# A change to a kernel

A Trainium2 kernel in Tile. Each change is traced through the code before it is run; then its result is given, and at the end why.

## The inputs

From the reference program:

~~~python
D_MODEL = 1024
BATCH = 1
SEQ = 512
DEPTH = 1
HG_WIDTH = D_MODEL // 2
HG_HEAD_DIM = 128
HG_HEADS = HG_WIDTH // HG_HEAD_DIM
ML_WIDTH = D_MODEL - HG_WIDTH
ML_V_DIM = 128
ML_HEADS = ML_WIDTH // ML_V_DIM
ML_QK_DIM = ML_V_DIM // 2
D_MIX = HG_WIDTH + ML_WIDTH
CONV_WIDTH = 4
D_FF = 2816
CHUNK = 64
EPS = 1e-6
SPLIT_SIZES = (HG_WIDTH, HG_WIDTH, HG_WIDTH, HG_WIDTH,
               ML_HEADS * ML_QK_DIM, ML_HEADS * ML_QK_DIM,
               ML_WIDTH, ML_WIDTH,
               ML_HEADS, ML_HEADS)
D_IN = 4 * HG_WIDTH + 2 * ML_HEADS * ML_QK_DIM + 2 * ML_WIDTH + 2 * ML_HEADS
kernel_name = "hymba_hgrn2_mlstm_macaron_sandwich"
_drawn_inputs = setup_inputs
def setup_inputs(seed: int = 0) -> dict:
    key = jax.random.key(seed)
    ks = jax.random.split(key, 16)
    nrm = jax.random.normal
    gate_bias = jnp.concatenate([
        0.1 * nrm(ks[8], (DEPTH, ML_HEADS)),
        jnp.linspace(3.0, 6.0, ML_HEADS)[None, :] + 0.1 * nrm(ks[9], (DEPTH, ML_HEADS))], axis=-1)
    return {
        "x": nrm(ks[0], (BATCH, SEQ, D_MODEL), jnp.float32),
        "norm_pre": 1.0 + 0.05 * nrm(ks[1], (DEPTH, 3, D_MODEL)),
        "norm_post": 1.0 + 0.05 * nrm(ks[2], (DEPTH, 3, D_MODEL)),
        "ffn1_w_in": nrm(ks[3], (DEPTH, D_MODEL, 2 * D_FF)) * D_MODEL ** -0.5,
        "ffn1_w_out": nrm(ks[4], (DEPTH, D_FF, D_MODEL)) * D_FF ** -0.5,
        "w_mix_in": nrm(ks[5], (DEPTH, D_MODEL, D_IN)) * D_MODEL ** -0.5,
        "conv_w": nrm(ks[6], (DEPTH, CONV_WIDTH, 2 * ML_HEADS * ML_QK_DIM)) * CONV_WIDTH ** -0.5,
        "conv_b": 0.02 * nrm(ks[7], (DEPTH, 2 * ML_HEADS * ML_QK_DIM)),
        "mlstm_gate_bias": gate_bias,
        "hgrn_lb_logits": 0.5 * nrm(ks[10], (DEPTH + 1, HG_WIDTH)),
        "hgrn_norm": 1.0 + 0.05 * nrm(ks[11], (DEPTH, HG_WIDTH)),
        "mlstm_norm": 1.0 + 0.05 * nrm(ks[12], (DEPTH, ML_WIDTH)),
        "w_mix_out": nrm(ks[13], (DEPTH, D_MIX, D_MODEL)) * D_MIX ** -0.5,
        "ffn2_w_in": nrm(ks[14], (DEPTH, D_MODEL, 2 * D_FF)) * D_MODEL ** -0.5,
        "ffn2_w_out": nrm(ks[15], (DEPTH, D_FF, D_MODEL)) * D_FF ** -0.5,
    }
def setup_inputs(seed=0):
    import zlib
    import numpy as np
    out = dict(_drawn_inputs(seed))
    spreads = {}
    factors = {'conv_b': 4.876}
    for name, (base, spread) in spreads.items():
        noise = np.random.default_rng([zlib.crc32(name.encode()), seed]).standard_normal(out[name].shape)
        drawn = base * np.exp(spread * noise) if base else spread * noise
        out[name] = __import__('jax').numpy.asarray(drawn.astype(out[name].dtype))
    for name, factor in factors.items():
        out[name] = (out[name] * factor).astype(out[name].dtype)
    return out
~~~

## The kernel

This version passes the check below. Parts that the changes do not touch are left out, as marked.

~~~python
from collections import deque
from contextlib import ExitStack, contextmanager
import concourse.bass as bass
import concourse.tile as tile
from concourse import mybir
from concourse.masks import make_identity
F32 = mybir.dt.float32
F32R = mybir.dt.float32r
AF = mybir.ActivationFunctionType
ALU = mybir.AluOpType
PSUM = bass.MemoryType.PSUM
P = 128
T = 512
D = 1024
FF = 2816
NT = T // P
ND = D // P
NF = FF // P
EPS = 1e-6
RAW, WBUF, PAD, LATE, NEXT, FRONT, STEP = 3, 4, 128, 112, 64, 96, 16
PAIRS = NF // 2
HALF = T // 2
KH = ND // 2
QUARTER = 256
FILL = (6, 5, 2, 2)
NH = 4
W = 512
HQ, HF, HI, HG, MQ, MV, MO, MG = 0, 512, 1024, 1536, 2048, 2560, 3072, 3584
LEVELS = (1, 64, 32, 16, 8, 4, 2)
TINY = 1e-37
I32 = mybir.dt.int32
# ... lines 32 to 68 left out
AGAIN, ROWS = (10,), (18, 19, 20, 21)
# ... lines 70 to 78 left out
    def __init__(self, key, loads, rows=None, adds=(), dst=None, sums=False):
        self.key, self.loads, self.rows, self.adds, self.dst, self.sums = key, loads, rows, adds, dst, sums
        self.reads = {key, *(k for pair in adds for k in pair)}
class Layer:
    def __init__(self, ctx, tc, aps):
# ... lines 84 to 87 left out
        self.cp, self.wp, self.sp, self.psp = pool("cp"), pool("wp"), pool("sp"), pool("psp", space=PSUM)
# ... lines 89 to 95 left out
        xq = {n: self.cp.tile([P, 2 * D + 2 * STEP * (n == 0)], F32R, name=f"xq{n}") for n in (1, 2, 3, 0)}
        self.xt = [xq[n] for n in range(4)]
        self.xq = [t[:, : 2 * D].rearrange("p (b k t) -> p b k t", b=2, k=KH) for t in self.xt]
        x0 = self.xt[0].rearrange("p (b x) -> p b x", b=2)[:, :, :D].rearrange("p b (k t) -> p b k t", k=KH)
        self.xh = [x0, *self.xq[1:]]
# ... lines 101 to 106 left out
    def nm(self, s):
        self.uid += 1
        return f"{s}_{self.uid}"
    def ps(self):
        return self.psp.tile([P, 512], F32, tag="ps", bufs=8, name=self.nm("ps"))
# ... lines 112 to 138 left out
    def mm3(self, ps, sh, sl, mh, ml, start, stop, **kw):
        mm = self.nc.tensor.matmul
        mm(ps, sh, mh, start=start, stop=False, **kw)
        mm(ps, sh, ml, start=False, stop=False, **kw)
        mm(ps, sl, mh, start=False, stop=stop, **kw)
    def xop(self, k, part, t0, t1):
        q = self.xq[2 * (t0 // HALF) + k // KH]
        return q[:, part, k % KH, t0 % HALF : (t1 - 1) % HALF + 1]
    def weights(self, items):
# ... lines 148 to 154 left out
        order = []
# ... lines 156 to 199 left out
    def split(self):
# ... lines 201 to 215 left out
        hi, lo = self.both(w)
        if it.sums:
            raw, hi, lo = (self.flat(v)[:, QUARTER:] for v in (raw, hi, lo))
        self.ready.append((w, it.dst is not None))
        rows = it.rows
# ... lines 221 to 232 left out
        with self.behind(*self.hold):
            for out, other in it.adds:
                o, c = self.raw[out], self.raw[other]
                late = out[1] >= (HEAD if out[0] == "f1" else 1)
                added = (nc.vector if late else nc.gpsimd).tensor_tensor(o, o, c, op=ALU.add)
# ... lines 238 to 242 left out
    def flat(self, v):
        return v.rearrange("p a b -> p (a b)")
# ... lines 245 to 278 left out
    def two(self, dst, i, src):
        v = slice((i % 2) * P, (i % 2 + 1) * P)
        self.nc.scalar.copy(dst[:, 0, :, v], src)
        self.low = self.nc.vector.tensor_tensor(dst[:, 1, :, v], src, dst[:, 0, :, v].bitcast(F32), op=ALU.subtract)
    def to_t(self, i, src, halves=(0, 1)):
# ... lines 284 to 296 left out
    def sums(self, i, src):
# ... lines 298 to 301 left out
        hi = lambda dst, src: nc.scalar.copy(dst[0][:, :, v], src)
# ... lines 303 to 306 left out
        a21, two = self.left["e1"], self.left["e2"]
# ... lines 308 to 357 left out
    def pre(self, i, g, turned=False):
# ... lines 359 to 362 left out
    def root(self, i, turned=False):
# ... lines 364 to 378 left out
        for ps, v in pieces:
# ... lines 380 to 383 left out
    def post1(self, i, y, parts, rms, pieces, g, out=None):
        nc = self.nc
        for ps, v in pieces:
# ... lines 387 to 392 left out
        turned, added = out is None and i == NT - 1, None
        for h, v in (late, (0, y)) if turned else ((0, y), late):
            x = self.xs[:, i, 512 * h : 512 * h + 512]
            with self.behind(*[added] * (turned and added is not None)):
                added = nc.vector.scalar_tensor_tensor(x, v, r, x, op0=ALU.mult, op1=ALU.add)
# ... lines 398 to 404 left out
    def last(self, mm, ys, pieces, g, after, trans, head, out=lambda i: ()):
# ... lines 406 to 429 left out
        (w, ps), (a, b) = self.head[t], ((0, 0), (0, 1), (1, 0))[m]
# ... lines 431 to 453 left out
    def open_ffn(self, ctx, second=False):
# ... lines 455 to 461 left out
        xq = [self.both(x) for x in self.xh]
        self.stay = [self.place(t, NEXT) for t in sq]
        self.left = {"p1": xq[0], "p2": xq[1], "p4": xq[3], "p5": xq[2], "p6": self.sq[0], "p7": self.sq[2], "p3": self.sq[1]}
# ... lines 465 to 469 left out
        w, left = self.held.pop("c" + p[1]) if p[0] == "e" else self.pull(feed), self.left[p]
# ... lines 471 to 475 left out
        ps = self.bank[into, t] = self.bank.get((into, t)) or self.ps()
# ... lines 477 to 584 left out
    def start(self, gpre):
        nc = self.nc
        odd = self.hf[:, 16:18, :].rearrange("p a t -> p (a t)")
# ... lines 588 to 616 left out
        step = lambda *gs: [next(g) for g in gs]
# ... lines 618 to 717 left out
        self.nc.vector.tensor_tensor(lo, src, hi.bitcast(F32), op=ALU.subtract)
    def h_tile(self, k2, dst=None):
        hi, lo = dst or self.s_place()
# ... lines 721 to 723 left out
    def h_quarters(self, k2, n=None):
        src = self.by_chunk(k2)
        once = lambda pool, tag, bufs, o: pool.tile([P, D], F32R, tag=tag, bufs=bufs, name=self.nm("once"))[:, o:]
        if n is not None:
            parts = self.x_place(n)
        else:
            places = [(self.wp, "raw", RAW, P - 2 * STEP), (self.cp, "gpre", 1, STEP // 2)]
# ... lines 731 to 737 left out
    def h_sums(self, k2, stay):
        a = self.by_chunk(k2)
        f = self.hf[:, 2 * k2 : 2 * k2 + 2, :]
        if not stay:
            f = self.sp.tile([P, 2, T], F32, tag="xn", bufs=1, name=self.nm("hsum"))
        v = f.rearrange("p k (c u t) -> p k u c t", u=2, t=P)
        tt = lambda out, x, y, op: self.nc.vector.tensor_tensor(out, x, y, op=op)
        tt(v[:, 0, 0], a[:, 0, 1], a[:, 0, 0], ALU.subtract)
        tt(v[:, 1, 0], v[:, 0, 0], a[:, 1, 0], ALU.add)
        tt(v[:, :, 1], a[:, :, 1], v[:, 1:2, 0].broadcast_to([P, 2, 2, P]), ALU.subtract)
# ... lines 748 to 753 left out
    def sums_ahead(self, f, h, k2, early=False):
# ... lines 755 to 761 left out
        yield
        for a, b, v in ((0, 2, q[:, 0, :1].broadcast_to([P, 2, QUARTER])), (2, 3, to[:, :1]), (3, 4, to[:, 2:3])):
            with self.behind(*([self.selected] if f == "f2" else [])):
                nc.gpsimd.dma_start(to[:, a:b], v, accum_op=ALU.add)
            yield
# ... lines 767 to 772 left out
    def make_sums(self):
# ... lines 774 to 777 left out
        self.making = [g for g in self.making if next(g, self) is not self]
    def ffn_out(self, gpost_row, scale, after, trans, head):
# ... lines 780 to 782 left out
        OF, QF, LF = OUT[f], QUARTERED[f], LAST[f]
# ... lines 784 to 806 left out
        def plain(C, w, h, i, v, begin):
            hi, lo = ([t[:, kk * 512 : (kk + 1) * 512] if len(t.shape) == 2 else t[:, kk] for kk in range(2)] for t in h)
            c = i // 2
            out = C[i % 2][v][:, QUARTER * c : QUARTER * (c + 1)]
            for kk in range(2):
                for n, (a, b) in enumerate(((hi, 0), (hi, 1), (lo, 0))):
                    mm(
                        out, a[kk][:, i * P : (i + 1) * P], w[:, b, kk, QUARTER * v : QUARTER * (v + 1)],
                        start=begin and c == kk == n == 0, stop=kk == 1 and n == 2, skip_group_check=True,
                    )
        def product(ps, A, B, begin):
            for c in range(2):
                for n, (a, b) in enumerate(((0, 0), (0, 1), (1, 0))):
# ... lines 820 to 840 left out
        def common(M, t):
            p1, q, x, y = t
            nc.scalar.copy(p1, M["p1"])
            tt(q, M["p5"], p1, ALU.subtract)
            tt(q, M["p6"], q, ALU.add)
            tt(x, q, M["p7"], ALU.subtract)
            tt(y, M["p5"], x, ALU.subtract)
            return {(1, 1): p1, (1, 0): q, (0, 0): x, (0, 1): y}
        def add(C, T, u):
            for v in range(2):
                tt(C[u][v], C[u][v], T[u, v], ALU.add)
        def pieces(C, i):
            c = slice(QUARTER * (i // 2), QUARTER * (i // 2 + 1))
            return [(C[i % 2][v][:, c], slice(QUARTER * v, QUARTER * (v + 1))) for v in range(2)]
        with self.behind(*([self.loaded] if self.second else [])):
            g = self.gain("gpost", gpost_row)
# ... lines 857 to 859 left out
        for half in range(2):
            C = [[self.ps() for _ in range(2)] for _ in range(2)]
            M, T, left = None, None, len(QF[half])
            for m, k2 in enumerate(OF[half][: PAIRS - LF * half]):
                more(n + 2)
                h, sums = made.popleft()
                if sums:
                    begin = M is None
                    if begin:
                        M = {p: self.ps() for p in ("p1", "p5", "p7", "p6")}
                    quartered(C, M, h, sums, begin, half and OF[1][m : m + 2] == list(TWICE)[::-1])
                    left -= 1
                    if left == 0:
                        T = common(M, [self.hf[:, j, :] for j in ROWS] if half else [self.st("c") for _ in range(4)])
                else:
                    w = self.pull()
                    more(len(seq) if half and m == PAIRS - LF - 1 else n + 3)
                    for i in (0, 2, 1, 3):
                        for v in range(2):
                            plain(C, w, h, i, v, m == 0)
                        if i > 1 and T and m == PAIRS - 1:
                            add(C, T, i % 2)
# ... lines 882 to 893 left out
        for k2 in OF[1][-LF:]:
# ... lines 895 to 900 left out
        add(C, T, 1)
        def chunk(i):
            vn = [(v, n) for v in range(2) for n in range(LF)]
            if i == 0:
                vn.sort(key=lambda f: f[1])
            for v, n in vn:
                plain(C, ws[n], hs[n], i, v, False)
                if v and i == NT - 1:
                    self.drop(ws[n])
                if v and n == LF - 1 and i == 0:
                    add(C, T, 0)
                if n == LF - 1:
                    yield 2 - v
        self.last(chunk, ys, lambda i: pieces(C, i), g, after, trans, head, lambda i: (self.hf[:, 4 + i, :],))
        self.holes()
    def fill(self, n):
        for _ in range(n):
            while self.jobs:
                try:
                    next(self.jobs[0])
                    break
                except StopIteration:
                    self.jobs.popleft()
    def until(self, name):
        while name not in self.got:
            self.fill(1)
    def job_f(self, name, then):
        w, ps = self.pull(), self.ps()
        if name in ("conv0", "conv1", "conv2", "conv3"):
            self.make_sums()
        for k in range(ND):
            self.in_k(ps, w, k, [(0, HALF), (HALF, T)])
            if k < ND - 1:
                yield
        self.drop(w)
# ... lines 936 to 945 stand in the diff
            if name in ("hi", "mv"):
# ... lines 947 to 953 stand in the diff
                    self.drop(w)
                if k2 == ND // 2 - 1:
                    then(i, acc[i])
                    if i == NT - 1:
                        self.got.add(name)
                yield
    def mix_items(self):
        w, wo = self.w_mix_in[0], self.w_mix_out[0]
        made = []
        def item(src, a, b, rows=None):
            key = ("mix", len(made))
            made.append(Item(key, [Load(key, src, a, b)], rows))
        def f(c0):
            for n in range(4):
                item(w[:, c0 + n * P : c0 + (n + 1) * P].rearrange("(k p) f -> p k f", p=P), ND, P)
# ... lines 969 to 977 left out
    def ffn_items(self, name, w_in, w_out):
# ... lines 979 to 994 left out
        def load(t, r, group=None, once=None):
            even = (SEQ.index(t) if second else t) % 2 == 0 and r != "c" if once is None else once in (5, 6, 9)
# ... lines 997 to 1000 left out
            key = (name, t, r) if once is None else (name, t, r, once)
            return Load(key, src, KH, 2 * P, *ring, 8, group)
        if second:
            once = [pt for pt in HEADS2 if pt[1] in ONCE]
            own = {pt: [load(pt[1], place[pt[0]], None if n in (7, 8) else name, n)] for n, pt in enumerate(once)}
            for t in SEQ:
                own[SUMS[t][0]] = own.get(SUMS[t][0], []) + [load(t, r) for r in "abdc"]
            for n, (p, t) in enumerate(ORDER2):
# ... lines 1009 to 1032 left out
    def lower_bound(self):
        nc, mc = self.nc, self.cp
# ... lines 1035 to 1038 left out
        nc.vector.tensor_tensor(e0, l0, mx, op=ALU.subtract)
        nc.vector.tensor_tensor(e1, l1, mx, op=ALU.subtract)
        nc.scalar.activation(e0, e0, AF.Exp)
        nc.scalar.activation(e1, e1, AF.Exp)
# ... lines 1043 to 1048 left out
    def small_params(self):
        nc = self.nc
        mc = self.cp
# ... lines 1052 to 1057 left out
        ):
            nc.sync.dma_start(self.prm[:, c : c + w.shape[1]], w)
        self.gb = mc.tile([36, 1], F32, name="gb")
        with self.behind(self.pow):
            nc.gpsimd.memset(self.gb, 0.0)
        bias = self.mlstm_gate_bias[0].rearrange("(g h) -> g h", g=2)
        for g in range(2):
            nc.sync.dma_start(self.gb[32 * g : 32 * g + 4, :], bias[g].rearrange("(h o) -> h o", o=1))
        self.tiny = mc.tile([P, 1], F32, name="tiny")
        self.one = mc.tile([P, 1], F32, name="one")
        with self.behind(self.pow):
            nc.gpsimd.memset(self.tiny, TINY)
# ... lines 1070 to 1088 stand in the diff
        nc.gpsimd.memset(self.sel.bitcast(I32), 0)
        for n in range(6):
            pat = [[0, 2], [0, 64]] if n < 4 else [[-1, 2], [0, 64]]
            base = -n if n < 4 else -2 * (n - 4)
            nc.gpsimd.affine_select(
                sel[:, n], sel[:, n], pattern=pat, compare_op=ALU.is_equal, fill=0.0, base=base, channel_multiplier=1
            )
        for r in (0, 32):
            self.selected = nc.gpsimd.tensor_copy(self.sel[r : r + 4], sel.rearrange("p n a b -> p n (a b)"))
    def forget_gates(self, mb):
        nc = self.nc
        self.kk, self.G = [], []
        fs = []
        for p in range(2):
            f = (self.sp, mb)[p].tile([P, 2, T], F32, tag=("xn", "tmp")[p], bufs=1, name=self.nm("f"))
# ... lines 1104 to 1110 left out
        self.fill(4)
        for p, f in enumerate(fs):
# ... lines 1113 to 1117 left out
            kk = mb.tile([P, 2, T], F32, tag="kk", bufs=2, name=self.nm("kk"))
            nc.vector.tensor_scalar(kk, f, -1.0, 1.0, op0=ALU.mult, op1=ALU.add)
            nc.scalar.activation(f, f, AF.Ln)
            self.kk.append(kk)
            self.fill(4)
        for p, f in enumerate(fs):
            G = mb.tile([P, 2, T], F32, tag="G", bufs=2, name=self.nm("G"))
            for a in range(2):
                for c in range(NT):
                    s = slice(c * P, (c + 1) * P)
                    nc.vector.tensor_tensor_scan(G[:, a, s], self.one.broadcast_to([P, P]), f[:, a, s], 0.0, op0=ALU.mult, op1=ALU.add)
            self.G.append(G)
            self.fill(4)
    def st(self, name, n=512):
        return self.sp.tile([P, n], F32, tag="st", bufs=4, name=self.nm(name))
    def hgrn_decays(self, p):
        nc = self.nc
        G, H = self.G[p], self.kk[p]
        nc.scalar.activation(H, H, AF.Ln, bias=self.tiny)
        nc.vector.tensor_tensor(H, G, H, op=ALU.subtract)
        chunks = lambda t: t.rearrange("p a (c t) -> p (a c) t", c=NT)
        end = chunks(G)[:, :, P - 1 : P]
        eg = self.eend[:, 8 * p : 8 * p + 8]
        nc.scalar.activation(eg.rearrange("p (n o) -> p n o", o=1), end, AF.Exp)
        nc.scalar.activation(
            self.qd[:, 2 * p : 2 * p + 2, :].rearrange("p a (c t) -> p a c t", c=3),
# ... lines 1144 to 1150 stand in the diff
        nc = self.nc
        qd = self.qd[:, 2 * p : 2 * p + 2, :]
        nc.vector.tensor_tensor(qd, self.q[p][:, :, P:], qd, op=ALU.mult)
        for a in range(2):
            pt = self.ps()
# ... lines 1156 to 1179 stand in the diff
        nc.vector.tensor_tensor(qe3, qe3, blk(q)[:, :, 1, :], op=ALU.mult)
        if c == 1:
            nc.vector.tensor_tensor(qe3, qe3, blk(kk)[:, :, 0, :], op=ALU.mult)
        yield
        sc = self.ps()
# ... lines 1185 to 1199 stand in the diff
        N = len(L)
        next(L[0])
        next(L[0])
        self.hgrn_diag(p)
        self.fill(per // 2)
        next(L[0])
        d = self.hgrn_decays(p)
        self.fill(per // 2)
        next(L[1])
        next(L[0])
        self.fill(per)
        for n in range(1, N, 2):
# ... lines 1212 to 1217 left out
                next(L[n - 1])
            next(L[n + 1])
            self.fill(2 * per)
            next(L[n])
            next(L[n + 1])
            if n == 1:
                self.hgrn_edges(p, d)
                then()
        next(L[N - 2])
# ... lines 1227 to 1240 stand in the diff
        banks = [self.ps() for _ in range(NT - 1)]
        for c, ps in enumerate(banks):
            for h in range(NH):
                nc.tensor.matmul(
                    ps[:, h * P : (h + 1) * P], self.kdt[:, h, c * P : (c + 1) * P], self.vh[:, c, h, :], start=True, stop=True
                )
        for c, ps in enumerate(banks):
            if c == 0:
                nc.vector.tensor_copy(self.S[:, :, 0, :], ps.rearrange("p (h v) -> p h v", h=NH))
            else:
                for h in range(NH):
# ... lines 1252 to 1255 left out
            self.fill(2)
    def gate_weights(self, mc, mb):
        nc = self.nc
        raw = mb.tile([P, ND, 8], F32, name="graw")
        nc.sync.dma_start(raw, self.w_mix_in[0][:, MG : MG + 8].rearrange("(k p) f -> p k f", p=P))
        self.gw = mb.tile([P, ND, 100], F32R, name="gw")
        nc.gpsimd.memset(self.gw.bitcast(I32), 0)
        for g in range(2):
            hi, lo = (self.gw[:, :, c0 + 32 * g : c0 + 32 * g + 4] for c0 in (0, 64))
            r = raw[:, :, 4 * g : 4 * g + 4]
            nc.gpsimd.tensor_copy(hi, r)
            nc.gpsimd.tensor_tensor(lo, r, hi.bitcast(F32), op=ALU.subtract)
    def job_rows(self):
        ps = self.ps()[:100]
        self.make_sums()
        for k in range(ND):
            for n in range(2):
                for m in range(2):
                    v = slice(HALF * m, HALF * (m + 1))
                    self.nc.tensor.matmul(
                        ps[:, v], self.gw[:, k, :], self.xop(k, n, HALF * m, HALF * (m + 1)),
                        start=k + n + m == 0, stop=k == ND - 1 and n == 1, skip_group_check=True,
                    )
            if k % 2 == 1 and k < ND - 1:
                yield
        self.z = self.mb.tile([36, 2, T], F32, tag="tmp", bufs=1, name="z")
        self.nc.scalar.copy(self.z[:, 1], ps[64:100])
        self.nc.vector.scalar_tensor_tensor(self.z[:, 0], ps[0:36], self.gb, self.z[:, 1], op0=ALU.add, op1=ALU.add)
        self.got.add("rows")
        yield
    def gate_rows(self, mc):
# ... lines 1287 to 1289 left out
        t = self.sp.tile([P, T], F32, tag="junk", bufs=1, name="rowt")
        M, B = t[0:4], t[32:36]
        nc.vector.scalar_tensor_tensor(lf, x, -1.0, x, op0=ALU.mult, op1=ALU.min)
        nc.scalar.activation(lf, lf, AF.Exp)
        nc.scalar.activation(lf, lf, AF.Ln, bias=1.0)
        self.fill(3)
        nc.vector.scalar_tensor_tensor(lf, x, 0.0, lf, op0=ALU.min, op1=ALU.subtract)
        nc.vector.tensor_tensor_scan(B, self.one[32:36].broadcast_to([4, T]), lf, 0.0, op0=ALU.mult, op1=ALU.add)
        nc.vector.tensor_copy(b, B)
        nc.vector.tensor_tensor(i, i, b, op=ALU.subtract)
        nc.vector.tensor_tensor_scan(M, i, i, 0.0, op0=ALU.max, op1=ALU.max)
        self.fill(3)
        nm = mc.tile([36, T], F32R, name="nm2")
        nc.gpsimd.memset(nm.bitcast(I32), 0)
        nc.vector.tensor_scalar(nm[0:4], M, -1.0, None, op0=ALU.mult)
        nc.vector.scalar_tensor_tensor(nm[32:36], M, -1.0, nm[0:4].bitcast(F32), op0=ALU.mult, op1=ALU.subtract)
        self.nm2 = nm
        nc.vector.tensor_tensor(b, b, M, op=ALU.add)
        nc.scalar.activation(b, b, AF.Exp, scale=-1.0)
        self.fill(1)
        def by_tokens():
            pt = self.ps()
            for c in range(NT):
                s = slice(c * P, (c + 1) * P)
                nc.tensor.transpose(pt[:, 4 * c : 4 * c + 4], i[:, s], self.ident[:4, :4])
                nc.tensor.transpose(pt[:, 16 + 4 * c : 20 + 4 * c], b[:, s], self.ident[:4, :4])
            self.aT = mc.tile([P, NT, NH], F32, name="aT")
            self.emT = mc.tile([P, NT, NH], F32, name="emT")
            nc.vector.tensor_copy(self.aT, pt[:, 0:16].rearrange("p (c h) -> p c h", c=NT))
            nc.vector.tensor_copy(self.emT, pt[:, 16:32].rearrange("p (c h) -> p c h", c=NT))
        return by_tokens
    def neg_m(self, n):
        ps = self.ps()
        mm = self.nc.tensor.matmul
        mm(ps, self.sel[:, n, :], self.nm2, start=True, stop=True)
        return ps
    def conv(self, n, ps):
# ... lines 1327 to 1332 stand in the diff
        for j in range(3):
            s = 3 - j
            nc.vector.scalar_tensor_tensor(y[:, s:], x[:, : T - s], tap(j), y[:, s:], op0=ALU.mult, op1=ALU.add)
    def mlstm_head(self, h):
        nc = self.nc
        nm = self.neg_m(h)
        nm4 = nm.rearrange("p (c t) -> p c t", c=NT)
        e = self.st("e")
        e4 = e.rearrange("p (c t) -> p c t", c=NT)
        nc.vector.tensor_tensor(e4, nm4, self.aT[:, :, h : h + 1].broadcast_to([P, NT, P]), op=ALU.add)
        nc.vector.tensor_copy(self.nend[:, h, :].rearrange("p (c o) -> p c o", o=1), nm4[:, :, P - 1 : P])
        nc.vector.tensor_scalar(e, e, 0.0, None, op0=ALU.min)
        nc.scalar.activation(e, e, AF.Exp)
        nc.gpsimd.affine_select(
            e4, e4, pattern=[[0, NT], [1, P]], compare_op=ALU.is_ge, fill=0.0, base=0, channel_multiplier=-1
        )
        yield
        o = 64 * (h % 2)
        sc = self.ps()
        for c in range(NT):
            s = slice(c * P, (c + 1) * P)
            nc.tensor.matmul(sc[:, s], self.qk[o : o + 64, 2 + h // 2, s], self.qk[o : o + 64, h // 2, s], start=True, stop=True)
            yield
        nc.vector.scalar_tensor_tensor(self.pT[:, h, :], sc, 0.125, e, op0=ALU.mult, op1=ALU.mult)
        yield
    def mlstm_scores(self, mc):
        nc = self.nc
        self.nend = mc.tile([P, NH, NT], F32, name="nend")
        self.pT = mc.tile([P, NH, T], F32, name="pT")
        H = [self.mlstm_head(h) for h in range(NH)]
        next(H[0])
        next(H[1])
        for h in range(0, NH, 2):
            self.fill(3)
            for g in H[h + 2 : h + 4]:
                next(g)
            self.fill(3)
            for _ in range(NT + 1):
                next(H[h])
                next(H[h + 1])
        w = mc.tile([P, NT, NH], F32, name="w")
        nc.vector.tensor_tensor(w, self.aT, self.nend.rearrange("p h c -> p c h"), op=ALU.add)
        nc.scalar.activation(w, w, AF.Exp)
# ... lines 1376 to 1380 left out
        for p in range(2):
            nm = self.neg_m(4 + p)
            ns = self.st("ns")
            nc.scalar.copy(ns, nm)
            n4 = ns.rearrange("p (c t) -> p c t", c=NT)
            d = self.st("dq", 3 * P)
            nc.vector.tensor_tensor(
                d.rearrange("p (c t) -> p c t", c=3), n4[:, 1:, :], n4[:, :3, P - 1 : P].broadcast_to([P, 3, P]), op=ALU.subtract
            )
            nc.scalar.activation(d, d, AF.Exp)
            dc = self.col(2)
            nc.vector.tensor_tensor(
                dc.rearrange("p (c o) -> p c o", o=1), n4[:, 1:3, P - 1 : P], n4[:, 0:2, P - 1 : P], op=ALU.subtract
            )
            nc.scalar.activation(dc, dc, AF.Exp)
# ... lines 1396 to 1401 left out
            nc.vector.tensor_tensor(
                self.kw[:, p].rearrange("p c (a d) -> p (c a) d", a=2),
                pt[:, : 3 * P].rearrange("p (n d) -> p n d", d=64),
                wp[:, :, None].broadcast_to([P, 6, 64]),
# ... lines 1406 to 1408 left out
            self.fill(3)
        banks = {}
        for c in range(3):
            for p in range(2):
                if c < 2:
                    for at in ((0, p), (1, p)) if c == 0 else ((2, p),):
                        ps = banks[at] = self.ps()
                        nc.tensor.matmul(
                            ps[:, :258], self.kw[:, p, at[0], :],
                            self.vm[:, at[0], 2 * p : 2 * p + 2, :].rearrange("p a v -> p (a v)"), start=True, stop=True,
                        )
            for p in range(2):
                ps = banks[c, p]
                for a in range(2):
                    r = slice(64 * a, 64 * a + 64)
                    v = slice(129 * a, 129 * a + 129)
# ... lines 1425 to 1430 left out
            self.fill(2)
    def hgrn_values(self, c):
        nc = self.nc
        ph = self.ps()
        for h in range(NH):
            o = ph[:, h * P : (h + 1) * P]
            nc.tensor.matmul(o, self.sT[:, 4 * h + c, :], self.vh[:, c, h, :], start=True, stop=c == 0)
            if c:
                nc.tensor.matmul(o, self.qd[:, h, (c - 1) * P : c * P], self.S[:, h, c - 1, :], start=False, stop=True)
        sq = self.sp.tile([P, 512], F32, tag="junk", bufs=1, name=self.nm("sq"))
        nc.scalar.activation(sq, ph, AF.Square)
        yield
# ... lines 1443 to 1445 left out
        yield
        y = self.y[:, c, :W]
        for h in range(NH):
            v = slice(h * P, (h + 1) * P)
            nc.vector.scalar_tensor_tensor(y[:, v], ph[:, v], f[:, h : h + 1], y[:, v], op0=ALU.mult, op1=ALU.mult)
        yield
    def mlstm_values(self, c):
        nc = self.nc
        s = slice(c * P, (c + 1) * P)
        pm = []
        for p in range(2):
# ... lines 1457 to 1459 left out
            for a in range(2):
                o = ps[:, 129 * a : 129 * a + 129]
                nc.tensor.matmul(o, self.pT[:, 2 * p + a, s], self.vm[:, c, 2 * p + a, :], start=c == 0, stop=c == 0 or a == 1)
            pm.append(ps[:, :258].rearrange("p (a v) -> p a v", a=2))
        sq = self.sp.tile([P, 512], F32, tag="junk", bufs=1, name=self.nm("sq"))
# ... lines 1465 to 1467 left out
        yield
# ... lines 1469 to 1478 left out
        yield
        for p in range(2):
            nc.vector.tensor_tensor(
                self.y[:, c, W + 256 * p : W + 256 * p + 256].rearrange("p (a v) -> p a v", a=2),
                pm[p][:, :, :P],
                f[:, 2 * p : 2 * p + 2].rearrange("p (a o) -> p a o", o=1).broadcast_to([P, 2, P]),
                op=ALU.mult,
            )
        yield
    def chunks(self, make, n):
        G = [make(c) for c in range(NT)]
        for s in range(NT + 2):
            for back in (2, 1, 0):
                if 0 <= s - back < NT:
                    next(G[s - back])
            self.fill(n)
    def mixer(self):
        nc, tc = self.nc, self.tc
        self.got, self.jobs = set(), deque()
        self.sums_due("f2", AHEAD, EARLY)
        with tc.tile_pool(name="ma", bufs=1) as ma:
            self.vh = ma.tile([P, NT, NH, P], F32, name="vh")
            self.vm = ma.tile([P, NT, NH, 129], F32, name="vm")
            self.qk = ma.tile([P, NT, T], F32, name="qk")
            self.sT = ma.tile([P, 16, P], F32, name="sT")
            self.qd = ma.tile([P, NH, 3 * P], F32, name="qd")
            self.kdt = ma.tile([P, NH, 3 * P], F32, name="kdt")
            self.S = self.kdt.rearrange("p h (c v) -> p h c v", v=P)
# ... lines 1507 to 1529 stand in the diff
                    nc.gpsimd.memset(self.vm[:, :, :, P : P + 1], 1.0)
                self.until("hq3")
                for n in range(NH):
                    nc.scalar.activation(self.q[n // 2][:, n % 2], qps[n], AF.Silu)
                self.hgrn_levels(0, kes, FILL[0])
                self.until("rows")
                nc.scalar.activation(self.qk, self.qk, AF.Silu)
                self.hgrn_levels(1, kes, FILL[1], self.gate_rows(ma))
            with tc.tile_pool(name="mc", bufs=1) as mc:
                self.y = mc.tile([P, NT, D], F32, name="y")
                self.jobs.append(self.job_t("hg", lambda i, ps: nc.scalar.activation(self.y[:, i, :W], ps, AF.Silu)))
                self.until("hi")
                self.hgrn_states()
                self.mlstm_scores(mc)
                self.jobs.append(self.job_t("mo", self.gate_mo))
                self.chunks(self.mlstm_values, FILL[2])
                self.until("hg")
                self.chunks(self.hgrn_values, FILL[3])
                self.until("mo")
                for i in range(NT):
                    self.to_t(i, self.y[:, i], (0,))
                self.mix_out0()
    def gate_mo(self, i, ps):
        nc = self.nc
        g = self.st("mo")
        nc.scalar.activation(g, ps, AF.Sigmoid)
        y = self.y[:, i, W:]
        nc.vector.tensor_tensor(y, y, g, op=ALU.mult)
    def mix_out0(self):
        self.g = self.gain("gpost", self.norm_post[0][1:2, :])
        acc = [self.ps() for _ in range(NT)]
        self.ys = []
        for part in range(2):
            ws = [self.pull() for _ in range(2)]
            for i in range(NT):
                if part:
                    self.to_t(i, self.y[:, i], (1,))
                for n, w in enumerate(ws):
                    for kk in range(2):
                        self.t_mm(acc[i], w, 2 * (2 * part + n) + kk, kk, i)
                if part:
                    self.ys.append(self.post0([(acc[i], slice(0, 512))], self.g, 1.0))
            for w in ws:
                self.drop(w)
    def mix_out1(self, *then):
        acc = [self.ps() for _ in range(NT)]
        ws = [self.pull() for _ in range(4)]
        def mm4(i):
            for k2, w in enumerate(ws):
                for kk in range(2):
                    self.t_mm(acc[i], w, 2 * k2 + kk, kk, i)
                if i == NT - 1:
                    self.drop(w)
                yield 3 - k2
        self.last(mm4, self.ys, lambda i: [(acc[i], slice(0, 512))], self.g, *then)
def layer(tc, aps):
    with ExitStack() as ctx:
# ... lines 1587 to 1595 left out
        def norm(i, row=None):
            if i == 0 and row is not None:
                gp[0] = L.gain("gpre", pre[row : row + 1, :])
# ... lines 1599 to 1611 left out
        def store(i):
            for h in range(2):
                v = slice(512 * h, 512 * h + 512)
                nc.sync.dma_start(out[0, i * P : (i + 1) * P, v], L.xs[:, i, v])
        with ExitStack() as f1:
            L.open_ffn(f1)
            with tc.manual_schedule():
                first = L.start_loads()
                L.warm()
                for i in range(NT):
                    for h in range(2):
                        v = slice(512 * h, 512 * h + 512)
# ... lines 1624 to 1628 left out
                    if i == 1:
                        nc.scalar.activation(L.col(), L.nhalf[:, :1], AF.Exp)
                while first:
                    L.load(first.popleft())
                gp[0] = L.cp.tile([P, D], F32, tag="gpre", bufs=1, name=L.nm("gpre"))
# ... lines 1634 to 1648 left out
def kernel(**inputs):
# ... lines 1650 to 1656 left out
    for name in _INS:
        a = _np.ascontiguousarray(inputs[name])
        arrays[f"in_{name}_dram"] = a
        args.append(nc.dram_tensor(f"in_{name}_dram", a.shape, _mybir.dt.from_np(a.dtype), kind="ExternalInput").ap())
    for i, (shape, dtype) in enumerate(_OUTS):
        dt = _mybir.dt.from_np(_np.dtype(dtype))
        args.append(nc.dram_tensor(f"out_{i}_dram", shape, dt, kind="ExternalOutput").ap())
# ... lines 1664 to 1667 left out
~~~

## The check

Each version is built for the chip and then run in the instruction-level simulator with its race detector on. The run must end, and the outputs must be finite and agree with the reference within bounds. A version can fail by a data race, a semaphore race, a deadlock, NaN or inf, wrong values, a read of memory that it has not written, or a refusal by the build. The simulator fills memory that was never written with NaN and refuses most reads of bytes that still belong to an earlier tile. Tile gives a tile its slot at its first write; tiles of one tag take their slots in the order in which the code first writes them, while other ready work may be reordered; a deadlock over slots is found when the kernel is built. The race detector takes semaphore waits and drains, with what follows from them, as order. Queue order serves between TensorE's matmuls and transposes, except in the row-tile case below; on another engine it does not order a compute instruction's write after an earlier compute instruction's read, whatever the distance. It also counts as data races, when nothing orders them, two engines on one PSUM bank and 32-partition quadrant, reads included; two matmuls from different row tiles of one tiling mode into one bank and quadrant; and two Pool instructions in which different Q7 cores both read or both write the same 16 partitions, the cores being counted from each operand's start partition. A wait on an engine's compute instruction covers its earlier compute instructions. Most reads of SBUF or PSUM bytes last written under another tensor's name are refused, padding included.

## Change 1, to the kernel above

~~~diff
--- before.py
+++ after.py
@@ -936,10 +936,15 @@
         then(ps)
         self.got.add(name)
         yield
-    def t_mm(self, ps, w, k, kk, i):
+    def t_mm(self, ps, w, k, kk, i, turned=None):
         s = (i * P, (i + 1) * P)
-        self.mm3(ps, self.xop(k, 0, *s), self.xop(k, 1, *s), w[:, 0, kk, :], w[:, 1, kk, :], k == 0, k == ND - 1)
-    def job_t(self, name, then):
+        xh, xl = (turned[:, i // 2, b, k, :] if turned is not None and i % 2 else self.xop(k, b, *s) for b in range(2))
+        self.mm3(ps, xh, xl, w[:, 0, kk, :], w[:, 1, kk, :], k == 0, k == ND - 1)
+    def turned_x(self, c, h):
+        k = slice(KH * h, KH * (h + 1))
+        for b in range(2):
+            self.nc.scalar.copy(self.xr[:, c, b, k, :], self.xq[2 * c + h][:, b, :, : P - 1 : -1].bitcast(F32))
+    def job_t(self, name, then, *order):
         acc = [self.ps() for _ in range(NT)]
         for k2 in range(ND // 2):
             w = self.pull()
@@ -947,7 +952,7 @@
                 self.make_sums()
             for i in range(NT):
                 for kk in range(2):
-                    self.t_mm(acc[i], w, 2 * k2 + kk, kk, i)
+                    self.t_mm(acc[i], w, 2 * k2 + kk, kk, i, *order)
                     if kk == 0:
                         yield
                 if i == NT - 1:
@@ -1070,19 +1075,21 @@
             nc.gpsimd.memset(self.one, 1.0)
     def masks(self, mc, mb):
         nc = self.nc
-        self.mask = mb.tile([P, len(LEVELS), 64], I32, name="mask")
+        self.mask = mb.tile([P, len(LEVELS), 2, 64], I32, name="mask")
         nc.gpsimd.memset(self.mask, 1)
         for n, c in enumerate(LEVELS):
-            m = self.mask[:, n, :].rearrange("p (b c) -> p b c", c=c)
-            pat = [[-2 * c, 64 // c], [0, c]]
-            nc.gpsimd.affine_select(m, m, pattern=pat, compare_op=ALU.is_ge, fill=0.0, base=0, channel_multiplier=1)
-            pat = [[2 * c, 64 // c], [0, c]]
-            nc.gpsimd.affine_select(m, m, pattern=pat, compare_op=ALU.is_ge, fill=0.0, base=c - 1, channel_multiplier=-1)
-        self.eye = mb.tile([P, P], I32, name="eye")
+            for odd in range(2):
+                m = self.mask[:, n, odd, :].rearrange("p (b c) -> p b c", c=c)
+                for sign, base in ((1, 0), (-1, c - 1)):
+                    base, step = (base + sign * (P - 1), -sign) if odd else (base, sign)
+                    pat = [[-2 * c * sign, 64 // c], [0, c]]
+                    nc.gpsimd.affine_select(m, m, pattern=pat, compare_op=ALU.is_ge, fill=0.0, base=base, channel_multiplier=step)
+        self.eye = mb.tile([P, 2, P], I32, name="eye")
         nc.gpsimd.memset(self.eye, 1)
-        nc.gpsimd.affine_select(
-            self.eye, self.eye, pattern=[[1, P]], compare_op=ALU.is_equal, fill=0.0, base=0, channel_multiplier=-1
-        )
+        for odd in range(2):
+            e = self.eye[:, odd, :]
+            pat, base, step = ([[1, P]], 1 - P, 1) if odd else ([[1, P]], 0, -1)
+            nc.gpsimd.affine_select(e, e, pattern=pat, compare_op=ALU.is_equal, fill=0.0, base=base, channel_multiplier=step)
         sel = mb.tile([4, 6, 2, 64], F32, tag="tmp", bufs=1, name="sel")
         nc.gpsimd.memset(sel, 1.0)
         self.sel = mc.tile([36, 6, P], F32R, name="selr")
@@ -1144,7 +1151,10 @@
             G.rearrange("p a (c t) -> p a c t", c=NT)[:, :, 1:, :], AF.Exp,
         )
         d = self.sp.tile([P, 2, T], F32, tag="xn", bufs=1, name=self.nm("ek"))
-        nc.vector.tensor_tensor(chunks(d), end.broadcast_to([P, 8, P]), chunks(H), op=ALU.subtract)
+        parity = lambda t: t.rearrange("p (n o) s -> p n o s", o=2)
+        for odd, out in enumerate((parity(chunks(d))[:, :, 0], parity(chunks(d))[:, :, 1, ::-1])):
+            e, h = (parity(t)[:, :, odd] for t in (end, chunks(H)))
+            nc.vector.tensor_tensor(out, e.broadcast_to([P, 4, P]), h, op=ALU.subtract)
         nc.scalar.activation(d, d, AF.Exp)
         return d
     def hgrn_edges(self, p, d):
@@ -1156,24 +1166,26 @@
             for c in range(NT - 1):
                 nc.tensor.transpose(pt[:, c * P : (c + 1) * P], d[:, a, c * P : (c + 1) * P], self.ident)
             nc.scalar.copy(self.kdt[:, 2 * p + a, :], pt[:, : 3 * P])
-    def rows(self, c):
-        return P if c == 1 else max(P - c, 72)
     def hgrn_level(self, p, n, ke):
         nc = self.nc
         c = LEVELS[n]
         q, kk, G = self.q[p], self.kk[p], self.G[p]
-        flat = lambda t: t.rearrange("p a t -> p (a t)")
-        blk = lambda t: flat(t).rearrange("p (b two c) -> p b two c", two=2, c=c)
+        blk = lambda t: t.rearrange("p a t -> p (a t)").rearrange("p (b two c) -> p b two c", two=2, c=c)
         qe = self.st("qe")
         qe3 = qe.rearrange("p (b c) -> p b c", c=c)
         if c > 1:
-            el = self.st("el")
-            el3 = el.rearrange("p (b c) -> p b c", c=c)
             ref = blk(G)[:, :, 0, c - 1 : c].broadcast_to([P, 512 // c, c])
             nc.vector.tensor_tensor(qe3, blk(G)[:, :, 1, :], ref, op=ALU.subtract)
-            nc.vector.tensor_tensor(el3, ref, blk(kk)[:, :, 0, :], op=ALU.subtract)
+            el = self.st("el").rearrange("p (m s) -> p m s", s=P)
+            for odd in range(2):
+                halves = lambda t: t.rearrange("p m (b two c) -> p m b two c", two=2, c=c)[:, :, :, 0, :]
+                chunk = lambda t: halves(t.rearrange("p a (c o s) -> p (a c) o s", o=2, s=P)[:, :, odd, :])
+                g = chunk(G)
+                nc.vector.tensor_tensor(
+                    halves(el[:, :, ::-1] if odd else el), g[:, :, :, c - 1 : c].broadcast_to(g.shape), chunk(kk), op=ALU.subtract
+                )
             nc.scalar.activation(qe, qe, AF.Exp)
-            nc.scalar.activation(blk(ke)[:, :, 0, :], el3, AF.Exp)
+            nc.scalar.activation(ke, el, AF.Exp)
         else:
             nc.vector.tensor_scalar(qe3, blk(kk)[:, :, 1, :], -1.0, 1.0, op0=ALU.mult, op1=ALU.add)
         yield
@@ -1185,15 +1197,15 @@
         if c == 1:
             nc.tensor.matmul(sc, self.one.broadcast_to([P, P]), qe, start=True, stop=True)
         else:
-            k8, q8 = flat(ke).rearrange("p (n s) -> p n s", s=P), qe.rearrange("p (n u) -> p n u", u=64)
-            r = self.rows(c)
-            for m in range(8):
-                nc.tensor.matmul(sc[:r, 64 * m : 64 * m + 64], k8[:, m, :r], q8[:, m], start=True, stop=True)
-        yield
-        r = self.rows(c)
-        so = self.sT[:, 8 * p : 8 * p + 8, :].rearrange("p n (b two c) -> p n b two c", two=2, c=c)[:, :, :, 1, :]
-        mk = self.mask[:, n : n + 1, :].broadcast_to([P, 8, 64]).rearrange("p n (b c) -> p n b c", c=c)
-        nc.vector.copy_predicated(so[:r], mk[:r], sc.rearrange("p (n b c) -> p n b c", n=8, c=c)[:r])
+            for m in range(NT):
+                v = slice(m * P, (m + 1) * P)
+                nc.tensor.matmul(sc[:, v], ke[:, m, :], qe[:, v], start=True, stop=True)
+        yield
+        two = lambda t: t.rearrange("p m (x c) -> p m x c", c=c)
+        so = self.sT[:, 8 * p : 8 * p + 8, :].rearrange("p (m o) t -> p m (o t)", o=2)
+        so = so.rearrange("p m (x two c) -> p m x two c", two=2, c=c)[:, :, :, 1, :]
+        mk = self.mask[:, n].rearrange("p o t -> p (o t)")[:, None, :].broadcast_to([P, NT, P])
+        nc.vector.copy_predicated(so, two(mk), two(sc.rearrange("p (m t) -> p m t", m=NT)))
         yield
     def hgrn_levels(self, p, kes, per, then=lambda: None):
         L = [self.hgrn_level(p, n, kes[n % 2]) for n in range(len(LEVELS))]
@@ -1227,14 +1239,19 @@
         next(L[N - 1])
     def hgrn_diag(self, p):
         nc = self.nc
+        kr = self.st("kr").rearrange("p (a n s) -> p a n s", a=2, n=2)
+        nc.scalar.copy(kr, self.kk[p].rearrange("p a (n o s) -> p a n o s", o=2, s=P)[:, :, :, 1, ::-1])
         for a in range(2):
             sc = self.ps()
             for c in range(NT):
                 s = slice(c * P, (c + 1) * P)
-                nc.tensor.matmul(sc[:, s], self.kk[p][:, a, s], self.q[p][:, a, s], start=True, stop=True)
+                k = kr[:, a, c // 2, :] if c % 2 else self.kk[p][:, a, s]
+                nc.tensor.matmul(sc[:, s], k, self.q[p][:, a, s], start=True, stop=True)
             h = 2 * p + a
+            two = lambda t: t.rearrange("p (n o s) -> p n (o s)", o=2, s=P)
             nc.vector.copy_predicated(
-                self.sT[:, 4 * h : 4 * h + 4, :], self.eye[:, None, :].broadcast_to([P, NT, P]), sc.rearrange("p (n s) -> p n s", s=P)
+                two(self.sT[:, 4 * h : 4 * h + 4, :].rearrange("p n s -> p (n s)")),
+                self.eye.rearrange("p o s -> p (o s)")[:, None, :].broadcast_to([P, 2, 2 * P]), two(sc),
             )
     def hgrn_states(self):
         nc = self.nc
@@ -1327,6 +1344,7 @@
         nc = self.nc
         x = self.st("cx")
         nc.scalar.copy(x, ps)
+        self.turned_x(n // 2, n % 2)
         tap = lambda j: self.prm[:, 4 * j + n : 4 * j + n + 1]
         y = self.qk[:, n, :]
         nc.vector.tensor_scalar(y, x, tap(3), self.prm[:, 16 + n : 17 + n], op0=ALU.mult, op1=ALU.add)
@@ -1507,23 +1525,22 @@
             self.eend = ma.tile([P, 16], F32, name="eend")
             with tc.tile_pool(name="mb", bufs=1) as mb:
                 self.mb = mb
-                kes = [mb.tile([P, 2, T], F32, name=f"ke{n}") for n in range(2)]
+                kes = [mb.tile([P, NT, P], F32, name=f"ke{n}") for n in range(2)]
                 self.q = [mb.tile([P, 2, T], F32, tag="q", bufs=2, name=f"q{p}") for p in range(2)]
+                self.xr = mb.tile([P, 2, 2, ND, P], F32R, name="xr")
                 qps = {}
                 for n in range(NH):
                     self.jobs.append(self.job_f(f"hq{n}", lambda ps, n=n: qps.__setitem__(n, ps)))
                 for n in range(4):
                     self.jobs.append(self.job_f(f"conv{n}", lambda ps, n=n: self.conv(n, ps)))
                 self.jobs.append(self.job_rows())
-                self.jobs.append(self.job_t("hi", lambda i, ps: nc.scalar.copy(self.vh[:, i].rearrange("p h v -> p (h v)"), ps)))
+                self.jobs.append(self.job_t("hi", lambda i, ps: nc.scalar.copy(self.vh[:, i].rearrange("p h v -> p (h v)"), ps), self.xr))
                 self.jobs.append(
                     self.job_t("mv", lambda i, ps: nc.scalar.copy(self.vm[:, i, :, :P], ps.rearrange("p (h v) -> p h v", h=NH)))
                 )
                 with tc.issue_after(self.pow.ins):
                     self.gate_weights(ma, mb)
                 self.forget_gates(mb)
-                for ke in kes:
-                    nc.scalar.copy(ke, self.kk[0])
                 with tc.issue_after(self.pow.ins):
                     nc.gpsimd.memset(self.sT, 0.0)
                     self.masks(ma, mb)
~~~

### Trace

1. The hunks, in order.
- `t_mm` gains `turned`; odd `i` then reads the stationary operand from `xr` instead of `xop`. New `turned_x` copies reversed `xq` into `xr`. `job_t` forwards `*order`.
- `mask` grows to `[P, 7, 2, 64]` and `eye` to `[P, 2, P]`, each with a mirrored plane for odd chunks.
- `hgrn_decays` writes odd chunks of `d` reversed.
- `hgrn_level` packs two chunks in each `ke[:, m, :]`; `rows` goes, and the matmuls become four of 128 columns.
- `hgrn_diag` takes a `kr` tile from tag `st`.
- `conv` calls `turned_x`.
- `kes` shrink to `[P, NT, P]`, `xr` `[P, 2, 2, ND, P]` appears in pool `mb`, and the fill of `kes` from `kk[0]` goes.

2. `turned_x`: the slice `: P - 1 : -1` on 256 tokens runs 255 down to 128, the odd chunk of half `c`. `xq[2*c+h]` agrees with `xop`'s `2 * (t0 // HALF) + k // KH`. Calls with n = 0, 1, 2, 3 give (c,h) = (0,0), (0,1), (1,0), (1,1), so all of `xr` is written. The four conv jobs and `job_rows` stand before `hi` in `self.jobs`, so every write precedes the first read. Source and target are both `[P, 4, 128]`. The source already holds F32R values, so copying them again changes nothing.

3. Does another user of `t_mm` see reversed rows? `mv`, `hg`, `mo` and both `mix_out` parts pass no `turned`, so they keep `xop`. Only `vh` is reversed, on odd c.

4. Is `vh` matched by its partners? `hgrn_values` contracts `self.sT[:, 4 * h + c, :]` with `vh[:, c, h, :]`; `hgrn_states` contracts `kdt` with it. `d` for odd chunks is written through `[:, :, 1, ::-1]`, and transposing puts reversed tokens on partitions, matching `vh` for c = 1. For c = 0 and 2 nothing is turned. Shapes in the subtraction: `end` gives `[P,4,1]` broadcast to `[P,4,128]`. Consistent.

5. Masks. For odd planes p is replaced by 127 − p: base becomes base + 127·sign and step −sign, with pattern −2c·sign. First trip c = 1, b = 0, sign 1: 127 − p ≥ 0; sign −1: p − 127 ≥ 0; only p = 127 stays, which is reversed key 0. Last trip c = 2, b = 31: 62 ≤ 127 − p ≤ 63·1, so p = 64, 65. For c = 64: p ≥ 64 stays. `eye` odd: p + j − 127 = 0. All correct.

6. Is `ke` fully written now that its fill is gone? The even pass of `el` writes blocks with two = 0. The odd pass writes position 127 − s for s in two = 0 blocks, which are two = 1 blocks. At c = 64 these are 0..63 and 64..127; at c = 2 they alternate in pairs. The `activation(ke, el, AF.Exp)` covers all 512, so no stale bytes are read. The unselected products are bounded too, since both exponents are at most 0 apart from the factor q.

7. Columns of `qe`: chunk pair m holds 64 queries of chunk 2m, then 64 of 2m+1. `mk` follows `(o t)`, and `so` merges `(m o) t` to 256 and picks two = 1, giving `[P, 4, 128/c, c]` for all three operands. Level c = 1 uses equal rows in `sc`, so the mirrored mask alone decides. Closed.

8. `kr` in tag `st` (4 slots): at `hgrn_diag` the `qe` of L[0] is live, `kr` is second, and a `cx` from `fill` may be third. The readers of `kr` follow directly; besides it they read only `kk` and `q`, and each `sc` they write takes a PSUM bank from `ps()`. No circular wait is seen. `kk` is still raw there, because `hgrn_decays` comes later.

9. Space in `mb`, the largest open question. Growth: `xr` 2·2·8·128·4 = 16384; `mask` 3584 − 1792 = 1792; `eye` 512; `kes` 4096 − 8192 = −4096. Net +14592 bytes per partition while `mb` is open. This is not small, so a lower bound is added up from printed shapes.

10. Pool `mb` after the change: kes 4096, q 8192, xr 16384, kk 8192, G 8192, tmp 4096, graw 256, gw 3200, mask 3584, eye 1024; total 57216.
Pool `ma`: vh 8192, vm 8256, qk 8192, sT 8192, qd 6144, kdt 6144, eend 64, `selr` 3072 (masks get `ma`), `nm2` 2048, aT and emT 128; total 50432.
Together 107648.

11. What stays open beneath: `xq` in `cp` 8320 + 3·8192 = 32896; `xs`, indexed by chunk and 1024 columns, 16384; `gpre` 4096; tag `st` 4·2048 = 8192, `xn` 4096, `junk` 2048; `ident` 512. Subtotal 68224, with 107648 making 175872.

12. Weights: a raw load is `KH` × `2 * P` fp32 = 4096 bytes; `RAW` is 3, so 12288. A split weight is indexed `w[:, b, kk, 512 columns]`, that is 2·2·512·4 = 8192; `WBUF` is 4, and `mix_out1` holds four at once, so 32768. The pool line using `WBUF` is left out, so these 32768 bytes rest on the name and on that use. Total 220928.

13. The limit: on the Trainium skill's SBUF page a partition has 224 KiB active and about 208 KiB after the DMA-descriptor scratch, 212992 bytes. The sum exceeds it by 7936, before the `gpost` gain, `prm` and small columns. The same sum for the passing version is 220928 − 14592 = 206336. Adding a 4096-byte `gpost` gives 210432, which fits with about 2.5 KiB left, so the estimate does not contradict the code that passes. Could the pool shrink elsewhere? `mc` opens only after `mb` closes, and nothing in the diff outside `mb` gives bytes back.

14. Operand legality, briefly: DVE and ACT patterns have three free dims at most, step −1 is a unit step in the Vector pages, and all starts are at partition 0. Whether the builder's slicing takes negative steps is not printed. PSUM use stays one bank per `ps()`, with matmul groups at disjoint columns that do not accumulate across each other.

15. Weighing: the algebra of reversal closes everywhere, with the packed `ke` the riskiest new read, closed by the two writes of `el`. The one fault is space: `xr` adds 16 KiB to a pool that stands at the mixer's peak, and the lower bound passes 208 KiB. It would be met while building, before any run. The weight-slot counts and an unseen setting of the scratch size leave room for a pass. The forecast is a refusal by the build for lack of SBUF.

Verdict before the run: the build refuses it (chance of passing: 36 in 100).

### Result

The version was refused by the build.

~~~text
ValueError: Not enough space for pool "mb" with 55.875 kb per partition, max_allocated=0 in MemoryType.SB. There was 42 kb per partition left
  Pool allocated at kernel.py:1526
  line 1682, in kernel: layer(tc, dict(zip(_INS + ["out"], args)))
  line 1603, in layer: with ExitStack() as ctx:
~~~

## Trying a fix

Steps 9 to 13 found it. The message's 55.875 kb for "mb" are step 10's 57216 bytes; only 42 kb were left, 13.875 too few. `xr` supplies 16 kb of them, so it must leave the pool: brief turned copies in existing `st` slots suffice.

~~~diff
--- before.py
+++ after.py
@@ -937,12 +937,12 @@
         self.got.add(name)
         yield
-    def t_mm(self, ps, w, k, kk, i, turned=None):
+    def t_mm(self, ps, w, k, kk, i, turned=False):
         s = (i * P, (i + 1) * P)
-        xh, xl = (turned[:, i // 2, b, k, :] if turned is not None and i % 2 else self.xop(k, b, *s) for b in range(2))
+        xh, xl = (self.xop(k, b, *s) for b in range(2))
+        if turned and i % 2:
+            xr = self.sp.tile([P, 2, P], F32R, tag="st", bufs=4, name=self.nm("xr"))
+            self.nc.scalar.copy(xr, self.xop(k, slice(0, 2), *s)[:, :, ::-1].bitcast(F32))
+            xh, xl = xr[:, 0, :], xr[:, 1, :]
         self.mm3(ps, xh, xl, w[:, 0, kk, :], w[:, 1, kk, :], k == 0, k == ND - 1)
-    def turned_x(self, c, h):
-        k = slice(KH * h, KH * (h + 1))
-        for b in range(2):
-            self.nc.scalar.copy(self.xr[:, c, b, k, :], self.xq[2 * c + h][:, b, :, : P - 1 : -1].bitcast(F32))
     def job_t(self, name, then, *order):
         acc = [self.ps() for _ in range(NT)]
@@ -1345,5 +1345,4 @@
         x = self.st("cx")
         nc.scalar.copy(x, ps)
-        self.turned_x(n // 2, n % 2)
         tap = lambda j: self.prm[:, 4 * j + n : 4 * j + n + 1]
         y = self.qk[:, n, :]
@@ -1528,5 +1527,4 @@
                 kes = [mb.tile([P, NT, P], F32, name=f"ke{n}") for n in range(2)]
                 self.q = [mb.tile([P, 2, T], F32, tag="q", bufs=2, name=f"q{p}") for p in range(2)]
-                self.xr = mb.tile([P, 2, 2, ND, P], F32R, name="xr")
                 qps = {}
                 for n in range(NH):
@@ -1535,5 +1533,5 @@
                     self.jobs.append(self.job_f(f"conv{n}", lambda ps, n=n: self.conv(n, ps)))
                 self.jobs.append(self.job_rows())
-                self.jobs.append(self.job_t("hi", lambda i, ps: nc.scalar.copy(self.vh[:, i].rearrange("p h v -> p (h v)"), ps), self.xr))
+                self.jobs.append(self.job_t("hi", lambda i, ps: nc.scalar.copy(self.vh[:, i].rearrange("p h v -> p (h v)"), ps), True))
                 self.jobs.append(
                     self.job_t("mv", lambda i, ps: nc.scalar.copy(self.vm[:, i, :, :P], ps.rearrange("p (h v) -> p h v", h=NH)))
~~~

Without `xr`, "mb" needs 40832 bytes, 39.875 kb, below the 42 kb left. Each turned copy takes 1024 bytes in a 2048-byte `st` slot, and its three matmuls follow without a yield, so no circular wait for the four slots is expected. Mixed F32 and F32R tags already occur in `once`. The remaining risk is the left-out part of `hgrn_levels` and a numerical or slot fault that the refused pool hid. Chance of passing: 83 in 100.

The patched version passed the check.

The run confirms that the build accepts `mb` without `xr` and that the turned copies in tag `st` compute right values; it was not run on a chip. The patch cures the fault and keeps the reversal whole. It gives up making the copies ahead, in the conv jobs: 8 copies become 16 smaller ones inside `hi`, each waited for by its matmuls. The code shows no other place to mend.

## Why change 1 failed

A pool's bytes per partition are reserved as a whole, so its request must fit in what the pools already open leave; this rule comes from the message. Before the change `mb` asked for 42624 bytes. That left likely 384 of 43008, since no other printed pool changed. `xr`, `mask` and `eye` add 18688 bytes and the packed `kes` give back 4096, so the net growth is 14592.

On a chip. The build refuses this version, so no program exists and nothing reaches a chip.

The trace in hindsight. Steps 9 and 10 decided it, with the growth and the total for `mb`.

Step 5 is false at "p = 64, 65": for c = 2, b = 31 the pattern offset is 2·2·31 = 124, so 124 ≤ 127 − p ≤ 125 and p = 2, 3. Step 13 is false at "about 2.5 KiB left": the message implies 384 bytes for the earlier version. Its excess of 7936 was a lower bound, and the true one is 14208.

Step 12 guessed the weight pools from left-out lines. The patched version settles step 14's doubt about negative steps, since it builds and passes with `::-1`, and it keeps the reversal arithmetic.

To carry over. When a change adds a tile to a pool open at the kernel's fullest point, sum that pool in bytes before and after, and check whether the new data could share a tag whose slots are already reserved.
